# A change to a kernel

A Trainium2 kernel in Tile. Each change is traced through the code before it is run; then its result is given, and at the end why.

## The inputs

From the reference program:

~~~python
D_MODEL = 1024
BATCH = 1
SEQ = 2048
DEPTH = 1
D_MIX = D_MODEL
HEAD_DIM = 64
N_Q_HEADS = 8
N_KV_HEADS = 2
Q_PER_KV = N_Q_HEADS // N_KV_HEADS
D_ATTN = N_Q_HEADS * HEAD_DIM
D_CONV = D_MIX - D_ATTN
CONV_WIDTH = 31
WINDOW = 128
BLOCK = 128
N_BUCKETS = 32
MAX_EXACT = N_BUCKETS // 2
MAX_DISTANCE = 128
D_FF = int(math.ceil(8 * D_MODEL / 3 / 256) * 256)
EPS = 1e-6
D_Q = N_Q_HEADS * HEAD_DIM
D_KV = N_KV_HEADS * HEAD_DIM
D_IN = D_Q + 2 * D_KV + 2 * D_CONV
kernel_name = "hymba_conformer_swa_sink_hybrid"
_drawn_inputs = setup_inputs
def setup_inputs(seed: int = 0) -> dict:
    key = jax.random.key(seed)
    ks = jax.random.split(key, 20)
    f = jnp.float32
    nrm = lambda k, shp, sc: jax.random.normal(k, shp, f) * sc
    gain = lambda k, n: 1.0 + 0.05 * jax.random.normal(k, (n,), f)
    return {
        "x": jax.random.normal(ks[0], (BATCH, SEQ, D_MODEL), f),
        "mix_pre_g": gain(ks[1], D_MODEL),
        "mix_post_g": gain(ks[2], D_MODEL),
        "ffn_pre_g": gain(ks[3], D_MODEL),
        "ffn_post_g": gain(ks[4], D_MODEL),
        "w_in": nrm(ks[5], (D_MODEL, D_IN), D_MODEL ** -0.5),
        "conv_dw": nrm(ks[6], (CONV_WIDTH, D_CONV), CONV_WIDTH ** -0.5),
        "conv_dw_b": nrm(ks[7], (D_CONV,), 0.02),
        "conv_ln_g": gain(ks[8], D_CONV),
        "conv_ln_b": nrm(ks[9], (D_CONV,), 0.02),
        "w_conv_pw": nrm(ks[10], (D_CONV, D_CONV), D_CONV ** -0.5),
        "attn_sinks": nrm(ks[11], (N_Q_HEADS,), 0.5),
        "rel_bias": nrm(ks[12], (N_BUCKETS, N_Q_HEADS), 0.5),
        "w_out": nrm(ks[13], (D_MIX, D_MODEL), D_MIX ** -0.5),
        "w_gate": nrm(ks[14], (D_MODEL, D_FF), D_MODEL ** -0.5),
        "w_up": nrm(ks[15], (D_MODEL, D_FF), D_MODEL ** -0.5),
        "w_down": nrm(ks[16], (D_FF, D_MODEL), D_FF ** -0.5),
    }
def setup_inputs(seed=0):
    import zlib
    import numpy as np
    out = dict(_drawn_inputs(seed))
    spreads = {}
    factors = {'conv_ln_b': 3.676, 'attn_sinks': 8.0}
    for name, (base, spread) in spreads.items():
        noise = np.random.default_rng([zlib.crc32(name.encode()), seed]).standard_normal(out[name].shape)
        drawn = base * np.exp(spread * noise) if base else spread * noise
        out[name] = __import__('jax').numpy.asarray(drawn.astype(out[name].dtype))
    for name, factor in factors.items():
        out[name] = (out[name] * factor).astype(out[name].dtype)
    return out
~~~

## The kernel

This version passes the check below. Parts that the changes do not touch are left out, as marked.

~~~python
import math
from contextlib import ExitStack
import numpy as np
import concourse.bacc as bacc
import concourse.bass as bass
import concourse.tile as tile
from concourse import bass_utils, mybir
from concourse._compat import with_exitstack
from concourse.masks import make_identity
F32 = mybir.dt.float32
F32R = mybir.dt.float32r
BF16 = mybir.dt.bfloat16
I8 = mybir.dt.int8
I32 = mybir.dt.int32
AF = mybir.ActivationFunctionType
ALU = mybir.AluOpType
PSUM = bass.MemoryType.PSUM
DRAM = bass.MemoryType.DRAM
S = 2048
D = 1024
DFF = 2816
P = 128
T = 512
NT = S // T
KC = D // P
NF = DFF // P
TAPS = 31
HALO = TAPS - 1
EPS = 1e-6
NEG = -1e30
@with_exitstack
def layer_kernel(ctx, tc, x, xT, cols, rows, sinks, relb, onehot, w_in, w_four, w_pw, w_out, w_gate, w_up, w_down, out):
    nc = tc.nc
    ctx.enter_context(nc.allow_non_contiguous_dma(reason="broadcast and skewed constant loads"))
    cst = ctx.enter_context(tc.tile_pool(name="cst", bufs=1))
    sb = ctx.enter_context(tc.tile_pool(name="sb", bufs=1))
    ps = ctx.enter_context(tc.tile_pool(name="ps", bufs=1, space=PSUM))
    dr = ctx.enter_context(tc.tile_pool(name="dr", bufs=1, space=DRAM))
    uid = [0]
    lab = ["X0"]
    def nm(s):
        uid[0] += 1
        return f"{s}@{lab[0]}_{uid[0]}"
    BUFS = dict(x=4, p=4, wx=1, gb=2, hl=8, ql=4, chl=5, mid=4, mb=2, fa=4, at=2, fc=3, glu=2, g2=1, y2=1, yt=1, raw=2, w=6, vd=2)
    def t_(tag, shape, dt=F32):
        return sb.tile(list(shape), dt, tag=tag, name=nm(tag), bufs=BUFS[tag])
    def f4(tag, shape=(P, D)):
        return t_(tag, shape)
    def f2(tag, shape=(P, T)):
        return t_(tag, shape)
    def hl(tag):
        return t_(tag, (P, 2, T), F32R)
    def sm(n, dt=F32):
        kind = "A" if lab[0][0] == "G" else lab[0][0]
        return sb.tile([P, 8], dt, tag="sm" + kind, name=nm("sm"), bufs={"C": 8, "W": 4}.get(kind, 16))[:, 0:n]
    def bank(tag, bufs):
        return ps.tile([P, T], F32, tag=tag, name=nm(tag), bufs=bufs)
    mm = lambda: bank("mm", 4)
    tr = lambda: bank("tr", 3)
    ct = lambda: bank("ct", 1)
# ... lines 61 to 63 left out
    def dve(op):
        def emit(*args, **kw):
# ... lines 66 to 68 left out
            elif pace["main"] is not None and pace["main"] is not pace["tied"]:
                tc.add_manual_dep(
# ... lines 71 to 84 left out
    def mat(*args, **kw):
        r = nc.tensor.matmul(*args, **kw)
        if not inlane[0]:
            lead_pe[0] = r
        return r
    def tied(r):
        if lead_pe[0] is not None and lead_pe[0] is not r:
            after_first(lead_pe[0], r)
        return r
    later = []
    def defer(n, emit):
        later.append([n, emit])
    def run_later():
        for item in later:
            item[0] -= 1
        while later and later[0][0] <= 0:
            later.pop(0)[1]()
    def split_w(raw, tag, low=None, made=False, on_pool=True):
        w = tag if not isinstance(tag, str) else hl(tag)
        if made:
            nc.sync.dma_start(w[:, 1].bitcast(F32), low)
        act(w[:, 0], raw, AF.Copy)
        if not made:
            (ptt if on_pool else vtt)(w[:, 1], raw, w[:, 0].bitcast(F32), ALU.subtract)
            if low is not None:
                (nc.gpsimd if on_pool or lab[0][0] == "W" else nc.sync).dma_start(low, w[:, 1].bitcast(F32))
        return w
    def weight(src, low, made, raw=None, on_pool=True):
        if raw is None:
            raw = t_("raw", (P, 2, T))
            nc.sync.dma_start(raw, src)
        return [split_w(raw[:, n], "w", low[n], made, on_pool) for n in range(2)]
    def kweight(u, made, raw=None):
        hs = weight(w_in[u].rearrange("p (a b) -> p a b", a=2), lo_in[u], made, raw, False)
        return [(hs[k // 4][:, 0, (k % 4) * P : (k % 4 + 1) * P], hs[k // 4][:, 1, (k % 4) * P : (k % 4 + 1) * P]) for k in range(KC)]
    def rsqrt(ssq, n, mean_over, beside_taps=True):
        v = sm(n)
        y = sm(n)
        t = sm(n)
        vts(v, ssq, 1.0 / mean_over, EPS, ALU.mult, ALU.add)
        vts(y.bitcast(I32), v.bitcast(I32), 1, None, ALU.logical_shift_right)
        vts(y.bitcast(I32), y.bitcast(I32), -1, 0x5F3759DF, ALU.mult, ALU.add)
        for _ in range(3):
            if beside_taps:
                ptt(t, y, y, ALU.mult)
                ptt(t, t, v, ALU.mult)
                nc.gpsimd.tensor_scalar(t, t, -0.5, 1.5, ALU.mult, ALU.add)
                ptt(y, t, y, ALU.mult)
            else:
                vtt(t, y, y, ALU.mult)
                stt(t, v, -0.5, t, ALU.mult, ALU.mult)
                stt(y, t, 1.5, y, ALU.add, ALU.mult)
        return y
    def rsqrt_one(a, b, behind):
        v, y, w, vs = (sm(1) for _ in range(4))
        first = stt(v, a, EPS, b, ALU.add, ALU.add)
        if behind is not None:
            after_first(behind, first)
        vts(y.bitcast(I32), v.bitcast(I32), 1, None, ALU.logical_shift_right)
        vts(y.bitcast(I32), y.bitcast(I32), -1, 0x5F3759DF, ALU.mult, ALU.add)
        vts(vs, v, -(2.0**-13), None, ALU.mult)
        for f, d in ((v, -3.0), (v, -12.0), (vs, 3 * 2.0**-5)):
            stt(w, y, f, y, ALU.mult, ALU.mult)
            stt(y, w, d, y, ALU.add, ALU.mult)
        return y
    def after_first(first, r, how=mybir.DependencyClass.NoSync):
        tc.add_manual_dep(
            r.ins,
            first.ins.name,
            mybir.DependencyInfo(how, mybir.DependencyReason.DATA),
            reason="order",
        )
    def three(o, pairs, first=True, last=True):
        n = 3 * len(pairs)
        i = 0
        for (sh, sl), (mh, ml) in pairs:
            for a, b in ((sh, mh), (sh, ml), (sl, mh)):
                mat(o, a, b, start=first and i == 0, stop=last and i == n - 1)
                i += 1
    lo_in = dr.tile([2 * KC - 2, 2, P, T], F32, name="lo_in")
    lo_out = dr.tile([2, KC, P, T], F32, name="lo_out")
    ident = cst.tile([P, P], F32, name="ident")
    make_identity(nc, ident)
    NCOL = cols.shape[1]
    colt = cst.tile([P, NCOL], F32, name="colt")
    nc.sync.dma_start(colt, cols)
    junk = cst.tile([P, D], BF16, name="junk")
# ... lines 172 to 182 left out
    ones = cst.tile([P, 1], F32, name="ones")
# ... lines 184 to 192 left out
    lnh = cst.tile([P, 8], F32, name="lnh")
    vts(lnh, colt[:, 20:28], 0.5, None, ALU.mult)
    snk = cst.tile([P, 8], F32, name="snk")
    nc.sync.dma_start(snk, sinks.partition_broadcast(P))
    nsnk = cst.tile([P, 8], F32, name="nsnk")
    vts(nsnk, snk, -1.0, None, ALU.mult)
    mixT = dr.tile([KC, P, S], F32, name="mixT")
    h_scr = dr.tile([S, D], F32, name="h_scr")
    w_join = dr.tile([4, P, D], F32, name="w_join")
    neg = cst.tile([P, 1], F32, name="neg")
    nc.vector.memset(neg, NEG)
    upper = cst.tile([P, P], I8, name="upper")
# ... lines 205 to 208 left out
    kz = cst.tile([P, 2, P + T], F32R, name="kz")
    nc.gpsimd.memset(kz[:, :, 0:P].bitcast(F32), 0.0)
    vtok = cst.tile([P, 5, P], F32, name="vtok")
    glu_scr = dr.tile([4, P, S], F32, name="glu_scr")
    hn_scr = dr.tile([S, D], F32, name="hn_scr")
    y_scr = dr.tile([4, P, S], F32, name="y_scr")
# ... lines 215 to 217 left out
    def load_x(t):
        lab[0] = f"A{t}"
        xs = []
        for i in range(4):
            xt = f4("x", (P, 2, T))
            nc.sync.dma_start(xt, xT[2 * i : 2 * i + 2, :, t * T : (t + 1) * T].rearrange("c p t -> p c t"))
            xs.append(xt)
        started.add(f"x{t}")
        return [xs]
    rn = {}
    def row_norms(ts, tag):
        lab[0] = f"A{ts[0]}"
        n = 4 * len(ts)
        ssq = sm(n)
        for i in range(n):
            xt = f4(tag)
            r0 = ts[0] * T + i * P
            nc.sync.dma_start(xt, x[r0 : r0 + P])
            act(junk, xt, AF.Square, accum_out=ssq[:, i : i + 1])
        r = rsqrt(ssq, n, D)
        for j, t in enumerate(ts):
            rn[t] = r[:, 4 * j : 4 * j + 4]
    def sum_squares(t, xs):
        lab[0] = f"A{t}"
        acc = f2("gb")
        for i in range(4):
            sq = f4("wx", (P, 2, T))
            act(sq, xs[i], AF.Square)
            for j in range(2):
                if i == 0 and j == 0:
                    continue
                vtt(acc, sq[:, 0] if i == 0 else acc, sq[:, j], ALU.add)
        return acc
    def norm_x(t, xs, acc):
        lab[0] = f"A{t}"
        bank_of = mm if t else ct
# ... lines 254 to 287 left out
    def stage_a(t, hn, done_with, hooks, post=None):
        L = f"A{t}"
        lab[0] = L
        rb = None
        def proj(u, bank_of=mm):
            raw = None
            if post and u in (6, 7):
                if u == 6:
                    early_raw.append(t_("yt", (P, 2, 2, T)))
                raw = early_raw[0][:, u - 6]
                nc.sync.dma_start(raw, w_in[u].rearrange("p (a b) -> p a b", a=2))
            w = kweight(u, t > 0, raw)
            o = bank_of()
            for k in range(KC):
                three(o, [(w[k], (hn[k][:, 0], hn[k][:, 1]))], k == 0, k == KC - 1)
            return o
# ... lines 304 to 325 left out
        def step(u):
            if u in hooks:
                hooks[u]()
            lab[0] = L
# ... lines 330 to 411 left out
    def stage_b(t):
        L = f"B{t}"
        q = qs[t]
        def freed(r):
            done_.append(r)
# ... lines 417 to 474 left out
        def back(b):
# ... lines 476 to 482 left out
            for g in range(2):
# ... lines 484 to 488 left out
                for i in range(4):
                    nc.tensor.transpose(o[:, i * P : (i + 1) * P], pr[:, 4 * g + i], ident)
                freed(act(pg[:, 1], o, AF.Copy))
                if not first:
# ... lines 493 to 500 left out
                    )
                pt.append(pg)
                yield 0.9
            yield YP
            lab[0] = L
            o = tr()
            lead = None
            for kb in (1,) if first else (0, 1):
                for g in (1, 0):
                    sl = slice(64 * g, 64 * g + 64)
                    r = mat(o[sl], vtok[:, b + 1, sl] if kb else vd[:, sl], pt[g][:, kb], start=first or kb == 0, stop=kb == 1)
                    if lead is None:
                        lead = r
                        pq = tc.cur_priority
# ... lines 515 to 525 left out
        live = {}
        def scores():
            for b in range(4):
                yield from front(b)
                if 0 < b < 3:
                    yield from back(b - 1)
        def rest():
            yield from back(2)
            yield YC
            yield from back(3)
        return scores(), rest()
    def conv_in(t, c):
        n = T if t < 2 else 2 * T
        g = (t_("glu", (P, 544)) if t < 2 else t_("g2", (P, HALO + 2 * T)))[:, 0 : HALO + n]
        if t == 0:
            nc.vector.memset(g[:, 0:HALO], 0.0)
            nc.sync.dma_start(g[:, HALO:], glu_scr[c, :, 0:T])
        else:
            nc.sync.dma_start(g, glu_scr[c, :, t * T - HALO : t * T + n])
        y = f2("fc") if t < 2 and c % 2 else t_("y2", (P, 2 * T))[:, 0:n]
        vts(y, g[:, 0:n], dwh[:, c, 0:1], dwb[:, c : c + 1], ALU.mult, ALU.add)
        return g, y
    def turner(yts, ycs, bank_of):
        def turn(c):
            b = bank_of()
            for s in range(4):
                nc.tensor.transpose(b[:, s * P : (s + 1) * P], ycs[c][:, s * P : (s + 1) * P], ident)
            n = 4 // len(yts)
            for i, yt in enumerate(yts):
                act(yt[:, :, c * P : (c + 1) * P], b[:, i * n * P : (i + 1) * n * P].rearrange("p (s c) -> p s c", c=P), AF.Copy)
        return turn
    def stage_taps(t):
        L = f"C{t}"
        n = T if t < 2 else 2 * T
        for c in range(4):
            while f"g{t if t < 2 else 3}{c}" not in started:
                yield None
            lab[0] = L
            g, y = conv_in(t, c)
            for j in range(1, TAPS):
                stt(y, g[:, j : j + n], dwh[:, c, j : j + 1], y, ALU.mult, ALU.add)
                yield 0.68 if t < 2 else 1.28
                lab[0] = L
            nc.sync.dma_start(y_scr[c, :, t * T : t * T + n], y)
            yield 0.68
    def stage_tail(t, bank_of=ct, sink=None, held=lambda c: False):
        L = f"C{t}"
        lab[0] = L
        if sink:
            yts = [t_("mid", (P, 2, 4 * P)) for _ in range(2)]
        else:
            yts = [t_("yt", (P, 4, 4 * P))]
        ycs = []
        turn = turner(yts, ycs, bank_of)
        ahead, step_, rest_, back_ = PACE[t > 1]
        def load(c):
            lab[0] = L
            if c < 4:
                ycs.append(f2("at" if sink else "fc"))
                nc.sync.dma_start(ycs[c], y_scr[c, :, t * T : (t + 1) * T])
        if ahead:
            load(0)
            yield ahead
        for c in range(4):
            load(c + 1 if ahead else c)
            turn(c)
            yield step_
        lab[0] = L
        rows_ = [yt[:, s] for yt in yts for s in range(yt.shape[1])]
        mv = sm(8).rearrange("p (s a) -> p s a", a=2)
        for s in range(4):
            st = sm(6)
            nc.vector.bn_stats(st, rows_[s])
            nc.vector.bn_aggr(mv[:, s], st)
        r = rsqrt(mv[:, :, 1], 4, 1.0, False)
        nmr = sm(4)
        stt(nmr, mv[:, :, 0], -1.0, r, ALU.mult, ALU.mult)
        yield rest_
        lab[0] = L
        for s in range(4):
            act(rows_[s], rows_[s], AF.Identity, scale=r[:, s : s + 1], bias=nmr[:, s : s + 1])
        for c in range(4):
            b = bank_of()
            for s in range(4):
                nc.tensor.transpose(b[:, s * P : (s + 1) * P], rows_[s][:, c * P : (c + 1) * P], ident)
            th = f2("fc")
            act(th, b, AF.Tanh, scale=lnh[:, c : c + 1], bias=lnh[:, 4 + c : 5 + c])
            v = f2("fc")
            act(v, b, AF.Identity, scale=ln_g[:, c : c + 1], bias=ln_b[:, c : c + 1])
            stt(v, th, 1.0, v, ALU.add, ALU.mult)
            nc.sync.dma_start(mixT[4 + c, :, t * T : (t + 1) * T], v)
            started.add(f"v{t}{c}")
            while held(c):
                yield None
            if sink:
                sink(c, v)
            yield back_
            lab[0] = L
    spare = []
    def spare_tile():
        if not spare:
            spare.append(t_("mb", (P, 2, T)))
        return spare[0]
    def stage_join():
# ... lines 630 to 633 left out
        def load(i):
            if i < len(srcs):
                lab[0] = "J0"
                raws[i] = spare_tile() if i % 2 else f4("wx", (P, 2, T))
                nc.sync.dma_start(raws[i], srcs[i])
        load(0)
# ... lines 640 to 642 left out
        for k in range(4):
            for n in range(2):
                lab[0] = "J0"
                right.append(split_w(raws[k][:, n], "mid" if k < 2 else "chl", on_pool=False))
            yield JS
            load(k + 2)
            yield JS
        for mp in range(2):
# ... lines 651 to 654 left out
            for m in range(2):
                for n in range(2):
                    lab[0] = "J0"
                    o = ct()
                    three(o, [((left[m][:, 0, k], left[m][:, 1, k]), (right[2 * k + n][:, 0], right[2 * k + n][:, 1])) for k in range(4)])
                    z = f2("fa")
# ... lines 661 to 665 left out
    def stage_x():
        lab[0] = "X0"
        rel = cst.tile([32, 8], F32, name="rel")
# ... lines 669 to 675 left out
        b_scr = dr.tile([8, 2 * P], F32, name="b_scr")
# ... lines 677 to 695 left out
    def ss(s):
        return slice((s % 4) * P, (s % 4 + 1) * P)
    def block_half(acc, units, n, first, L, bank_of, s0=0):
        cs = slice(n * T, (n + 1) * T)
        for i in range(len(acc)):
            s = i + s0
            lab[0] = L
            o = bank_of()
            three(o, [((a[s // 4][:, 0, ss(s)], a[s // 4][:, 1, ss(s)]), (w[:, 0], w[:, 1])) for a, w in units])
            if first:
                act(acc[i][:, cs], o, AF.Copy)
            else:
                vtt(acc[i][:, cs], acc[i][:, cs], o, ALU.add)
            yield 0.65 * len(units)
    def load_gb(row):
        gb = []
        for n in range(2):
            t = f2("gb")
            nc.sync.dma_start(t, rows[row, n * T : (n + 1) * T].partition_broadcast(P))
            gb.append(t)
        return gb
    def post_scale(acc, gb, r):
        for n in range(2):
            cs = slice(n * T, (n + 1) * T)
            tied(stt(acc[:, cs], acc[:, cs], r, gb[n], ALU.mult, ALU.mult))
    def stage_w(w, spill, G, atag, htag, mtag, bank_of, norm=None):
        L = f"W{w}"
        lab[0] = L
        acc = [f4(atag) for _ in range(4)]
        def operand(m):
            a = hl(htag)
            act(a[:, 0], m, AF.Copy)
            vtt(a[:, 1], m, a[:, 0].bitcast(F32), ALU.subtract)
            return [a]
        def acts(gi, ms=None):
            return [operand(m) for m in ms or load(gi)]
        stage = spare_tile() if w == 1 else None
        def load(gi):
            ms = []
            pair_ = stage if w else t_("wx", (P, 2, T)) if gi == 0 else None
            for c in range(G * gi, G * gi + G):
                ms.append(pair_[:, c % 2] if pair_ is not None else f2(mtag))
                nc.sync.dma_start(ms[-1], mixT[c, :, w * T : (w + 1) * T])
            return ms
# ... lines 740 to 744 left out
        for gi in range(KC // G):
            aa = nxt
            for n in range(2):
                lab[0] = L
                more = gi + 1 < KC // G
                if n == 0 and more:
                    if G * gi + G == 4:
                        ld.until(f"C{w}")
                        lab[0] = L
                    rows_next = load(gi + 1)
# ... lines 755 to 757 left out
                ws = weight(src[:, :, n * T : (n + 1) * T].rearrange("c p t -> p c t"),
                            lo_out[n, 2 * gi : 2 * gi + 2], w > 0, on_pool=False)
                yield from block_half(acc, list(zip(aa, ws)), n, gi == 0, L, bank_of)
        last = norm_w(w, spill, acc, mtag)
        if norm:
            norm(last)
        else:
            yield from last
    def row_sums(ws, ma):
        n0, n1 = [slice(w * T, (w + 1) * T) for w in ws]
        def sums(c, a22):
            lab[0] = f"W{ws[0]}"
            a, b = [t_("chl", (P, 2, T)) for _ in range(2)]
            nc.sync.dma_start(a, mixT[c::4, :, n0].rearrange("j p t -> p j t"))
            nc.sync.dma_start(b[:, 0], mixT[c, :, n1])
            (a11, a12), (a21, s3) = [(t[:, 0], t[:, 1]) for t in (a, b)]
            for to, o, p_, op, q_ in ((1, s3, a11, ALU.subtract, a21), (2, a21, a21, ALU.add, a22),
                                      (0, a11, a21, ALU.subtract, a11), (3, a12, a12, ALU.subtract, a11)):
                vtt(o, p_, q_, op)
                nc.sync.dma_start(ma[to, c], o)
        return sums
    def stage_v(ws, ma, mb_, accs, gbs):
        L = f"W{ws[0]}"
# ... lines 781 to 783 left out
        steps = [(ty, c) for ty in range(7) for c in range(4)]
        rawa, rawb, opsd = {}, {}, {}
        def left(ty, c):
            if ty < 2:
                return mixT[4 * ty + c : 4 * ty + c + 2, :, cols_[0]]
            if ty == 4:
                return mixT[4 + c : 6 + c, :, cols_[1]]
            return ma[{2: 0, 3: 1, 5: 2, 6: 3}[ty], c : c + 2]
        def right(ty, c):
            if ty in (0, 1, 6):
                return (w_join if ty else w_out)[c : c + 2, :, n1 if ty == 6 else n0]
            return mb_[{2: 1, 3: 2, 4: 3, 5: 0}[ty], c : c + 2]
        def load(h):
            if 2 * h < len(steps):
                lab[0] = L
                rb = t_("raw", (P, 2, T))
                nc.sync.dma_start(rb, right(*steps[2 * h]).rearrange("j p t -> p j t"))
                ra = (t_("g2", (P, HALO + 2 * T)) if h % 2 else t_("y2", (P, 2 * T)))[:, 0 : 2 * T].rearrange("p (j t) -> p j t", j=2)
                nc.sync.dma_start(ra, left(*steps[2 * h]).rearrange("j p t -> p j t"))
                for j in range(2):
                    rawa[2 * h + j], rawb[2 * h + j] = ra[:, j], rb[:, j]
        def split(i):
            if i < len(steps):
                lab[0] = L
                b = split_f(rawb[i], hl("w"))
                lo(rawb.pop(i), b, False)
                a = split_f(rawa[i], hl("ql"))
                lo(rawa.pop(i), a, False)
                opsd[i] = a, b
        def after(ty, b):
            lab[0] = L
            o = banks[b]
            (c11, c12), (c21, c22) = [(acc[b][:, n0], acc[b][:, n1]) for acc in accs]
            u1, u2 = c21, c12
            if ty == 0:
                act(u1, o, AF.Copy)
            elif ty == 1:
                nc.vector.tensor_copy(c11, o)
                act(o, u1, AF.Copy)
            elif ty == 2:
# ... lines 824 to 830 left out
                vtt(c22, c22, o, ALU.add)
            else:
                act(c12, o, AF.Copy)
        def begin():
            load(0)
            load(1)
            yield 8.0
            for i in range(3):
                split(i)
                yield 1.0
        def go():
            load(2)
            yield 3.0
            lab[0] = L
            banks.extend([tr(), tr(), tr(), ct()])
            for acc, tag in zip(accs, ("mid", "chl")):
                acc += [f4(tag) for _ in range(4)]
            for i, (ty, c) in enumerate(steps):
                split(i + 3)
                if i % 2 == 0:
                    load(i // 2 + 3)
                if i == len(steps) - 4:
                    lab[0] = L
                    gbs.extend(load_gb(0))
                for b in range(4):
                    lab[0] = L
                    a, w = opsd[i]
                    ah, al = a[:, 0, ss(b)], a[:, 1, ss(b)]
                    for z, (p_, q_) in enumerate(((ah, w[:, 0]), (ah, w[:, 1]), (al, w[:, 0]))):
                        mat(banks[b], p_, q_, start=i == 0 and z == 0, stop=c == 3 and z == 2, skip_group_check=True)
                    if c == 3:
                        after(ty, b)
                    yield 0.69
                del opsd[i]
        return begin(), go()
    def norm_w(w, spill, acc, mtag, gb=None):
        L = f"W{w}"
        lab[0] = L
        gb = gb or load_gb(0)
        ssq = sm(4)
        xts = []
        if w > 1:
            for s in range(4):
                xts.append(f4("w"))
                nc.sync.dma_start(xts[s], x[w * T + s * P : w * T + (s + 1) * P])
        for s in range(4):
            act(junk, acc[s], AF.Square, accum_out=ssq[:, s : s + 1])
            yield 0.5
            lab[0] = L
        r = rsqrt(ssq, 4, D, False)
        yield 3
        lab[0] = L
        ssq2 = sm(4)
        for s in range(4):
            lab[0] = L
            post_scale(acc[s], gb, r[:, s : s + 1])
            r0 = w * T + s * P
            if xts:
                vtt(acc[s], xts[s], acc[s], ALU.add)
            elif s == (2 if mtag == "fa" else 0):
                xt = f4("wx")
                nc.sync.dma_start(xt, x[r0 : r0 + P])
                vtt(acc[s], xt, acc[s], ALU.add)
            else:
                for n in range(2):
                    cs = slice(n * T, (n + 1) * T)
                    xt = f2(mtag if s == 1 else "fa")
                    nc.sync.dma_start(xt, x[r0 : r0 + P, cs])
                    vtt(acc[s][:, cs], xt, acc[s][:, cs], ALU.add)
            nc.sync.dma_start(h_scr[r0 : r0 + P], acc[s])
            act(junk, acc[s], AF.Square, accum_out=ssq2[:, s : s + 1])
            if s == 2:
                flags.add("root")
            yield 5.0 if w < 2 else 3.5
        lab[0] = L
        r2 = rsqrt(ssq2, 4, D, False)
        yield 3
        flags.discard("root")
        lab[0] = L
        for s in range(4):
            act(acc[s], acc[s], AF.Copy, scale=r2[:, s : s + 1])
        if spill:
            yield 2.0
            lab[0] = L
            for s in range(4):
                r0 = w * T + s * P
                nc.sync.dma_start(hn_scr[r0 : r0 + P], acc[s])
        yield 0.1
        hns[w] = acc
    hns = {}
    def load_cols(w, k, tag):
        t = f2(tag, (P, 4, P))
        nc.sync.dma_start(t, hn_scr[w * T : (w + 1) * T, k * P : (k + 1) * P].rearrange("(s p) c -> p s c", p=P))
        return t
    def split_f(x, w):
        act(w[:, 0], x, AF.Copy)
        return w
    def lo(x, w, on_pool):
        (ptt if on_pool else vtt)(w[:, 1], x, w[:, 0].bitcast(F32), ALU.subtract)
    OPTAG = {
        0: dict(B11=["x"] * 4, B21=["hl"] * 4, T1=["mid", "mid", "mb", "mb"], T2=["ql"] * 4, T3=["p"] * 4,
                T4=["yt", "yt", "mid", "mid"], B22=["hl"] * 4),
        2: dict(B11=["ql"] * 4, B21=["mid"] * 4, T1=["hl"] * 4, T2=["hl"] * 4, T3=["x"] * 4,
                T4=["yt", "yt", "mb", "mb"], B22=["p"] * 4),
    }
    COLTAG = {0: ["fc", "at", "fc", "at"], 2: ["fc", "at", "fc", "at"]}
    def turned(w, k, bank_of, tag):
        c = load_cols(w, k, tag)
        b = bank_of()
        for s in range(4):
            nc.tensor.transpose(b[:, s * P : (s + 1) * P], c[:, s], ident)
        return b
    def op_tile(ws, ops, n, k, spare):
        tag = OPTAG[ws[0]][n][k]
        if tag == "yt":
            if "yt" not in spare:
                spare["yt"] = t_("yt", (P, 2, 2, T), F32R)
            w = spare["yt"][:, k]
        else:
            w = hl(tag)
        ops.setdefault(n, []).append(w)
        return w
    def stage_h_plain(ws, ops, n, off):
        L = f"H{ws[0]}"
        for k in range(4):
            lab[0] = L
            b = turned(ws[0], k + off, tr if ws[0] else ct, COLTAG[ws[0]][k] if ws[0] else "fa")
            u = (t_("g2", (P, HALO + 2 * T)) if k % 2 else t_("y2", (P, 2 * T)))[:, 0:T] if ws[0] else t_("chl", (P, 2, T))[:, 0]
            act(u, b, AF.Copy, scale=g_ffn[:, k + off : k + off + 1])
            nc.scalar.dma_start(hT[ws[0] // 2][k + off], u)
            o = op_tile(ws, ops, n, k, {})
            act(o[:, 0], u, AF.Copy)
            lo(u, o, False)
            yield 2.0
    def stage_h_sums(ws, ops):
        L = f"H{ws[0]}"
        spare = {}
        for k in range(4):
            lab[0] = L
            ct_ = COLTAG[ws[0]]
            g1, g2 = g_ffn[:, k : k + 1], g_ffn[:, k + 4 : k + 5]
            own = t_("chl", (P, 2, T))
            nc.sync.dma_start(own, hT[ws[0] // 2][k :: 4].rearrange("j p t -> p j t"))
            own = own[:, 0], own[:, 1]
            b12 = turned(ws[1], k, tr, ct_[2])
            b22 = turned(ws[1], k + 4, tr, ct_[3])
            r = t_("chl", (P, 2, T))
            t = t_("chl", (P, 2, T))
            act(r[:, 1], b12, AF.Copy, scale=g1)
            b = op_tile(ws, ops, "B22", k, spare)
            act(b[:, 0], b22, AF.Copy, scale=g2)
            yield 1.5
            lab[0] = L
            stt(r[:, 0], b12, g1, own[0], ALU.mult, ALU.subtract)
            stt(t[:, 0], b22, g2, r[:, 0], ALU.mult, ALU.subtract)
            stt(r[:, 1], b22, g2, r[:, 1], ALU.mult, ALU.subtract)
            stt(b[:, 1], b22, g2, b[:, 0].bitcast(F32), ALU.mult, ALU.subtract)
            vtt(t[:, 1], own[1], t[:, 0], ALU.subtract)
            yield 3
            for n, x in (("T1", r[:, 0]), ("T2", t[:, 0]), ("T3", r[:, 1]), ("T4", t[:, 1])):
                lab[0] = L
                o = op_tile(ws, ops, n, k, spare)
                act(o[:, 0], x, AF.Copy)
                lo(x, o, False)
                yield 0.8
    STEPS = [("A", "A11", "B11"), ("C", "S1", "T1"), ("B", "S2", "T2"), ("A", "A12", "B21"),
             ("B", "S3", "T3"), ("C", "S4", "B22"), ("B", "A22", "T4")]
    MATS = [(src, pr) for pr in range(NF // 2) for src in (w_gate, w_up)]
    def product(o, w, op, first):
        n = 0
        for k in range(4):
            ks = slice(k * P, (k + 1) * P)
            for a, b in ((0, 0), (0, 1), (1, 0)):
                mat(o, w[:, a, ks], op[k][:, b], start=first and n == 0, stop=n == 11, skip_group_check=not first)
                n += 1
    def stage_pre(ws, ops, mid, keep):
        PRE, two = PRES[ws[0]], TWO[ws[0]]
        L = f"F{ws[0]}"
# ... lines 1009 to 1012 left out
        def load(q):
            if q < len(seq) and q % 2 == 0:
                lab[0] = L
                m, half = seq[q]
                raw = t_("raw", (P, 2, T))
                for j in range(2):
                    src, pr = MATS[m + j]
                    nc.sync.dma_start(raw[:, j], src[2 * pr][:, half * T : (half + 1) * T])
                    raws[q + j] = raw[:, j]
        def stored(q):
            return q == len(seq) or q < len(seq) and seq[q][1] and seq[q][0] < two
        def fetch(q):
            if stored(q):
                lab[0] = L
                kept[q] = f2("gb")
                nc.sync.dma_start(kept[q], keep[seq[q][0] if q < len(seq) else 0])
        def split(q):
            if q < len(seq):
                lab[0] = L
                raw = raws.pop(q)
                wops[q] = split_f(raw, hl("w"))
                lo(raw, wops[q], False)
        def seed(q):
            if q < len(seq) and stored(q):
                lab[0] = L
                seeded[seq[q][0]] = mm()
                act(seeded[seq[q][0]], kept.pop(q), AF.Copy)
# ... lines 1040 to 1074 left out
    def stage_p1(ws, ops, mid, keep):
        PRE = PRES[ws[0]]
        L = f"F{ws[0]}"
# ... lines 1078 to 1082 left out
        def loads(m):
            if m < len(MATS):
                lab[0] = L
                src, pr = MATS[m]
                r0 = t_("raw", (P, 2, T))
                nc.sync.dma_start(r0, src[2 * pr].rearrange("p (a b) -> p a b", a=2))
                r1 = t_("chl", (P, 2, T))
                nc.sync.dma_start(r1, src[2 * pr + 1].rearrange("p (a b) -> p a b", a=2))
                raws[m] = dict(A11=r0[:, 0], A12=r0[:, 1], A21=r1[:, 0], A22=r1[:, 1])
        def sums(m):
            if m < len(MATS):
                lab[0] = L
                r = raws[m]
                s12 = t_("chl", (P, 2, T))
                r["S1"], r["S2"] = s12[:, 0], s12[:, 1]
                vtt(r["S1"], r["A21"], r["A22"], ALU.add)
                vtt(r["S2"], r["S1"], r["A11"], ALU.subtract)
                s34 = t_("chl", (P, 2, T))
                r["S3"], r["S4"] = s34[:, 0], s34[:, 1]
                vtt(r["S3"], r["A11"], r["A21"], ALU.subtract)
                vtt(r["S4"], r["A12"], r["S2"], ALU.subtract)
        wops = {}
        kept = {}
        def split(q):
            if q < len(todo):
                m, j, i, n = todo[q]
                lab[0] = L
                wops[q] = split_f(raws[m][STEPS[i][1]], hl("w"))
                lo(raws[m][STEPS[i][1]], wops[q], ws[0] and i in POOL_LO)
        def fetch(m):
            if m < PRE:
                lab[0] = L
                kept[m] = t_("glu", (P, 544))[:, 0:T]
                nc.sync.dma_start(kept[m], keep[m])
# ... lines 1117 to 1206 left out
    def quarters(lo_, hi_):
        return [w[:, n * T : (n + 1) * T] for w in (lo_, hi_) for n in range(2)]
    def finish(L, gb, jobs, pool=True):
        lab[0] = L
        n_ = len(jobs)
        ssq = sm(4)
        for j, (rows_, halves) in enumerate(jobs):
# ... lines 1214 to 1220 left out
        for j, (rows_, halves) in enumerate(jobs):
# ... lines 1222 to 1229 left out
    def stage_p2(ws, am, td, last=False):
        L = f"G{ws[0]}"
# ... lines 1232 to 1235 left out
        rawa, rawb, opsd = {}, {}, {}
        LAST = 6 if last else 0
        nn = len(steps) - LAST
        def source(ty, pr):
            if ty in (0, 1, 6):
                n = ty == 6
                return w_down[2 * pr + (ty > 0), :, n * T : (n + 1) * T]
            return td[{2: 1, 3: 2, 4: 3, 5: 0}[ty], pr]
# ... lines 1244 to 1261 left out
        def split(i):
            if i < len(steps):
                lab[0] = L
                b = split_f(rawb[i], hl(("ql" if i >= len(steps) - 4 else "w") if last else "hl"))
                lo(rawb.pop(i), b, False)
                if last and i == len(steps) - 2:
                    rest.append(t_("yt", (P, 2, 2, T), F32R))
                a = split_f(rawa[i], rest[0][:, i % 2] if last and i >= len(steps) - 2 else hl("hl"))
                lo(rawa.pop(i), a, False)
                opsd[i] = a, b
        def chain(i, b, start, stop):
            a, w = opsd[i]
            ah, al = a[:, 0, ss(b)], a[:, 1, ss(b)]
            for z, (p_, q_) in enumerate(((ah, w[:, 0]), (ah, w[:, 1]), (al, w[:, 0]))):
                mat(banks[b], p_, q_, start=start and z == 0, stop=stop and z == 2, skip_group_check=True)
        kept = {}
        def home(name, tag, b):
            if (name, b // 2) not in kept:
                kept[name, b // 2] = f4(tag, (P, 2, T))
            return kept[name, b // 2][:, b % 2]
        def copy(b, o, src):
            if b % 2:
                act(o, src, AF.Copy)
            else:
                nc.vector.tensor_copy(o, src)
        sse = sm(4) if last else None
        gbs = []
        def rows_of(b, odd):
            r0 = ws[odd] * T + b * P
            return slice(r0, r0 + P)
        def scale_even(h):
            for b in (2 * h, 2 * h + 1):
                lab[0] = L
                c = home("c11", "x", b)
                act(junk[:, 0:T], c, AF.Square, scale=D**-0.5, accum_out=sse[:, b : b + 1])
                ptt(c, c, gbs[0], ALU.mult)
                yield 4.0
# ... lines 1299 to 1336 left out
        N = 3 if last else 2
# ... lines 1338 to 1382 left out
    clk = [0.0]
    def since(lane, name, dt):
        return name in lane.done and clk[0] >= lane.done[name] + dt
    class Lane:
        def __init__(self, rate, lag):
            self.lag = lag
            self.rate = rate
            self.rates = {}
            self.items = []
            self.credit = 0.0
            self.done = {}
            self.hold = lambda: False
        def add(self, name, gen, needs=None):
            self.items.append((name, gen, needs))
        def pump(self, dt):
# ... lines 1398 to 1400 left out
            while self.items and self.credit > 0:
# ... lines 1402 to 1418 left out
                inlane[0] = False
        def until(self, name):
            while name not in self.done:
                assert self.items, name
                n, gen, needs = self.items[0]
                assert not needs or needs(), n
                was = inlane[0]
                inlane[0] = True
                for c in gen:
                    assert c is not None
                inlane[0] = was
                self.done[n] = clk[0]
                self.items.pop(0)
    RC0, RC1, RC2, RC3, RW0, RW, RB, LC = 0.7, 1.1, 0.35, 0.9, 1.7, 1.25, 0.8, 100
    TAPS0 = 6
    NWARM = 9
    FILL = (1, 1, 1, 0, 0, 0, 0, 0)
    CS = 10
    YC = 3
    YP = 1.5
    PACE = (0, 0.5, 12, 2), (9.0, 2.5, 14, 3.5)
    RT = 0.47
    NS = 12
    AHEAD = 3
    PRES = {0: 20, 2: 16}
    TWO = {0: 0, 2: 0}
    POOL_LO = (3, 6)
    PRE_S0, PRE_S2 = 22, 16
    H1, H2, H3, H4 = 0, 4, 7, 11
    NH = 24
    EARLY = 12
    JL, JS = 10, 2
    lb = Lane(RB, 0)
    lc = Lane(RC0, LC)
    lw = Lane(RW0, 0)
    lf = Lane(1.2, 0)
    lh = Lane(1.2, 0)
# ... lines 1456 to 1458 left out
    lh.rates = {"N1": 1.2, "S0": 0.9, "B11.2": 0.8, "S2": 0.9}
    lc.rates = {"T0": RC0, "T1": RC1, "T2": RC2}
    lw.rates = {"W0": RW0, "V0": 2.0, "C2": 1.0, "V": RW}
    ld.rates = {"C3": 1.0}
    def run(gen):
        for c in gen:
            clk[0] += c
            for lane in lanes:
                lane.pump(c)
    def mark(gen, name):
        for c in gen:
            yield c
            started.add(name)
    lb.add("X", stage_x(), lambda: "x1" in started)
    lw.add("W0", stage_w(0, True, 2, "x", "hl", "fa", mm), lambda: "A3" in started and "J" in ld.done)
    TGA = [["hl"] * 8, ["mid"] * 4 + ["chl"] * 4, ["hl"] * 8, ["mid"] * 4 + ["hl"] * 4]
    xa = {}
    warm = ct()
    for _ in range(NWARM):
        mat(warm[:, 0:P], ident, ident, start=True, stop=True)
    hn_a = {0: split_x(0, x0, None, range(KC))}
    for t in range(3):
        lc.add(f"T{t}", stage_taps(t))
    ld.add("J", stage_join(), lambda: "A2" in started)
    for t in range(2):
        ld.add(f"C{t}", stage_tail(t), lambda t=t: since(lc, f"T{t}", CS))
    for t in range(NT):
        hooks = {}
        if t + 1 < NT:
            def h1(t=t + 1):
                xa[t] = load_x(t)
            def h3(t=t + 1):
                xa[t][2] = next(xa[t][2])
            def h4(t=t + 1):
                hn_a[t] = split_x(t, xa[t][0], xa[t][2], range(4))
            def pair_of(i, t=t + 1):
                hn_a.setdefault(t, [])
                hn_a[t] += split_x(t, xa[t][0], xa[t][2], range(2 * i, 2 * i + 2))
            def h0(t=t + 1):
                row_norms([t] if t == 1 else [2, 3], "p" if t == 1 else "hl")
            def h2(t=t + 1):
                xa[t] += [rn[t], norm_x(t, xa[t][0], rn[t])]
                next(xa[t][2])
# ... lines 1502 to 1507 left out
            if t < 2:
                hooks.update({(9 if t == 0 else 8) + i: lambda i=i, f=pair_of: f(i) for i in range(4)})
        run(mark(stage_a(t, hn_a[t], (lambda n: lb.until(f"{n}{t-1}")) if t else (lambda n: None), hooks,
                         None if t else norm_x(0, x0, sum_squares(0, x0))), f"A{t}"))
        for n, part in zip((f"S{t}", f"B{t}"), stage_b(t)):
            lb.add(n, part)
        if t == 2:
            hn_a[t + 1] += split_x(t + 1, xa[t + 1][0], xa[t + 1][2], range(4, KC))
    lw.until("W0")
    mids = [dr.tile([7, NF // 2, P, T], F32, name=f"mids{i}") for i in range(2)]
    hT = [dr.tile([KC, P, T], F32, name=f"hT{i}") for i in range(2)]
    td = dr.tile([4, NF // 2, P, T], F32, name="td")
    keeps = [dr.tile([PRES[2 * i], P, T], F32, name=f"keeps{i}") for i in range(2)]
    ws, ops = (0, 1), {}
    for n, off in (("B11", 0), ("B21", 4)):
        lh.add(n + ".0", stage_h_plain(ws, ops, n, off), lambda: since(lw, "W0", NH))
    run(stage_w(1, True, 2, "mid", "hl", "fc", mm, norm=lambda g: lh.add("N1", g)))
    lc.rates["T2"] = RC3
    lc.hold = lambda: "root" in flags or f"P0.{PRE_S0}" in started and "S0" not in lh.done
    lh.add("S0", stage_h_sums(ws, ops), lambda: f"P0.{PRE_S0}" in started and "B3" in lb.done)
    run(stage_pre(ws, ops, mids[0], keeps[0]))
    vs = [dr.tile([4, 4, P, T], F32, name=f"vs{i}") for i in range(2)]
    todo = [(quarters(w_down[2 * i], w_down[2 * i + 1]), td, i) for i in range(NF // 2)]
    todo += [(quarters(w_out[i], w_join[i]), vs[1], i) for i in range(4)]
    lt.add("TS", stage_tsums(todo, "G0"))
    lc.rates["T2"] = RC2
    run(stage_p1(ws, ops, mids[0], keeps[0]))
    lt.until("TS")
    ws, ops = (2, 3), {}
    accs, gbv = ([], []), []
    over = lambda: since(lc, "T2", CS)
    v0, v1 = stage_v(ws, *vs, accs, gbv)
    lw.add("V0", v0, over)
    lw.add("C2", stage_tail(2))
    ld.add("C3", stage_tail(3, tr, row_sums(ws, vs[0]), lambda c: f"v2{c}" not in started), over)
    lw.add("V", v1, lambda: "C3" in ld.done)
    for w in ws:
        lw.add(f"N{w}", norm_w(w, True, accs[w - 2], None, gbv))
    lh.add("B11.2", stage_h_plain(ws, ops, "B11", 0), lambda: since(lw, "N2", NS))
    lh.add("B21.2", stage_h_plain(ws, ops, "B21", 4))
    run(stage_p2((0, 1), mids[0], td))
    lw.until("N3")
    lh.add("S2", stage_h_sums(ws, ops), lambda: f"P2.{PRE_S2}" in started and since(lw, "N3", NS))
    run(stage_pre(ws, ops, mids[1], keeps[1]))
    lf.until("E0.3")
    run(stage_p1(ws, ops, mids[1], keeps[1]))
    run(stage_p2(ws, mids[1], td, True))
def _bucket_onehot():
    d = np.arange(P)
    df = np.maximum(d, 1).astype(np.float32)
    large = 16 + (np.log(df / np.float32(16)) / np.float32(math.log(8)) * np.float32(16)).astype(np.int32)
    bucket = np.where(d < 16, d, np.minimum(large, 31))
    oh = np.zeros((32, 2 * P), np.float32)
    i = np.arange(2 * P - 1)
    oh[bucket[(P - 1 - i) % P], i] = 1.0
    return oh
def kernel(x, mix_pre_g, mix_post_g, ffn_pre_g, ffn_post_g, w_in, conv_dw, conv_dw_b,
           conv_ln_g, conv_ln_b, w_conv_pw, attn_sinks, rel_bias, w_out,
           w_gate, w_up, w_down):
    f = lambda a: np.asarray(a)
    cc = np.ascontiguousarray
    col = lambda a, n: f(a).reshape(n, P).T
    cols = cc(np.concatenate([
        col(mix_pre_g, 8), col(ffn_pre_g, 8), col(conv_dw_b, 4), col(conv_ln_g, 4), col(conv_ln_b, 4),
# ... lines 1572 to 1577 left out
    units += [512 + ar, 640 + ar]
    pair = lambda i: np.concatenate([64 * i + np.arange(64), 64 * (4 + i) + np.arange(64)])
    units += [pair(i) for i in range(4)]
    wi = f(w_in)[:, np.concatenate(units)]
    def kblocks(w):
        n = w.shape[1] // P
        return cc(w.reshape(-1, P, n, P).transpose(2, 1, 0, 3).reshape(n, P, -1))
# ... lines 1585 to 1603 left out
    aps = [nc.dram_tensor(n, a.shape, F32, kind="ExternalInput").ap() for n, a in args]
    out = nc.dram_tensor("out", (S, D), F32, kind="ExternalOutput").ap()
    with tile.TileContext(nc, schedule_with_timeline_sim=True) as tc:
        layer_kernel(tc, *aps, out)
    nc.finalize()
# ... lines 1609 to 1611 left out
~~~

## The check

Each version is built for the chip and then run in the instruction-level simulator with its race detector on. The run must end, and the outputs must be finite and agree with the reference within bounds. A version can fail by a data race, a semaphore race, a deadlock, NaN or inf, wrong values, a read of memory that it has not written, or a refusal by the build. The simulator fills memory that was never written with NaN and refuses most reads of bytes that still belong to an earlier tile. Tile gives a tile its slot at its first write; tiles of one tag take their slots in the order in which the code first writes them, while other ready work may be reordered; a deadlock over slots is found when the kernel is built.

## Change 1, to the kernel above

~~~diff
--- before.py
+++ after.py
@@ -805,7 +805,7 @@
         def split(i):
             if i < len(steps):
                 lab[0] = L
-                b = split_f(rawb[i], hl("w"))
+                b = split_f(rawb[i], hl("mid"))
                 lo(rawb.pop(i), b, False)
                 a = split_f(rawa[i], hl("ql"))
                 lo(rawa.pop(i), a, False)
@@ -843,7 +843,7 @@
             yield 3.0
             lab[0] = L
             banks.extend([tr(), tr(), tr(), ct()])
-            for acc, tag in zip(accs, ("mid", "chl")):
+            for acc, tag in zip(accs, ("w", "chl")):
                 acc += [f4(tag) for _ in range(4)]
             for i, (ty, c) in enumerate(steps):
                 split(i + 3)
@@ -869,10 +869,12 @@
         gb = gb or load_gb(0)
         ssq = sm(4)
         xts = []
-        if w > 1:
-            for s in range(4):
-                xts.append(f4("w"))
+        def row(s):
+            if w > 1 and s < 4:
+                xts.append(f4("w" if w == 2 and s > 1 else "raw"))
                 nc.sync.dma_start(xts[s], x[w * T + s * P : w * T + (s + 1) * P])
+        for s in range(4 if w == 2 else 2):
+            row(s)
         for s in range(4):
             act(junk, acc[s], AF.Square, accum_out=ssq[:, s : s + 1])
             yield 0.5
@@ -887,6 +889,7 @@
             r0 = w * T + s * P
             if xts:
                 vtt(acc[s], xts[s], acc[s], ALU.add)
+                row(len(xts))
             elif s == (2 if mtag == "fa" else 0):
                 xt = f4("wx")
                 nc.sync.dma_start(xt, x[r0 : r0 + P])
@@ -901,7 +904,7 @@
             act(junk, acc[s], AF.Square, accum_out=ssq2[:, s : s + 1])
             if s == 2:
                 flags.add("root")
-            yield 5.0 if w < 2 else 3.5
+            yield 3.5 if w == 2 else 5.0
         lab[0] = L
         r2 = rsqrt(ssq2, 4, D, False)
         yield 3
@@ -934,11 +937,11 @@
                 T4=["yt", "yt", "mb", "mb"], B22=["p"] * 4),
     }
     COLTAG = {0: ["fc", "at", "fc", "at"], 2: ["fc", "at", "fc", "at"]}
-    def turned(w, k, bank_of, tag):
-        c = load_cols(w, k, tag)
+    def turned(w, k, bank_of, tag, rows_=None):
+        c = load_cols(w, k, tag) if rows_ is None else None
         b = bank_of()
         for s in range(4):
-            nc.tensor.transpose(b[:, s * P : (s + 1) * P], c[:, s], ident)
+            nc.tensor.transpose(b[:, s * P : (s + 1) * P], c[:, s] if c is not None else rows_[s][:, k * P : (k + 1) * P], ident)
         return b
     def op_tile(ws, ops, n, k, spare):
         tag = OPTAG[ws[0]][n][k]
@@ -954,7 +957,7 @@
         L = f"H{ws[0]}"
         for k in range(4):
             lab[0] = L
-            b = turned(ws[0], k + off, tr if ws[0] else ct, COLTAG[ws[0]][k] if ws[0] else "fa")
+            b = turned(ws[0], k + off, tr if ws[0] else ct, "fa", hns[ws[0]] if ws[0] else None)
             u = (t_("g2", (P, HALO + 2 * T)) if k % 2 else t_("y2", (P, 2 * T)))[:, 0:T] if ws[0] else t_("chl", (P, 2, T))[:, 0]
             act(u, b, AF.Copy, scale=g_ffn[:, k + off : k + off + 1])
             nc.scalar.dma_start(hT[ws[0] // 2][k + off], u)
@@ -1542,11 +1545,12 @@
     ld.add("C3", stage_tail(3, tr, row_sums(ws, vs[0]), lambda c: f"v2{c}" not in started), over)
     lw.add("V", v1, lambda: "C3" in ld.done)
     for w in ws:
-        lw.add(f"N{w}", norm_w(w, True, accs[w - 2], None, gbv))
-    lh.add("B11.2", stage_h_plain(ws, ops, "B11", 0), lambda: since(lw, "N2", NS))
+        lw.add(f"N{w}", norm_w(w, w == 3, accs[w - 2], None, gbv))
+    lh.add("B11.2", stage_h_plain(ws, ops, "B11", 0), lambda: since(lw, "N2", 1))
     lh.add("B21.2", stage_h_plain(ws, ops, "B21", 4))
     run(stage_p2((0, 1), mids[0], td))
     lw.until("N3")
+    lh.until("B21.2")
     lh.add("S2", stage_h_sums(ws, ops), lambda: f"P2.{PRE_S2}" in started and since(lw, "N3", NS))
     run(stage_pre(ws, ops, mids[1], keeps[1]))
     lf.until("E0.3")
~~~

### Trace

1. The diff, hunk by hunk.
 - `stage_v.split`: the right operand `b` moves from tag `w` (6 slots) to `mid` (4 slots), shape `(P, 2, T)`, 4 KiB per partition.
 - `stage_v.go`: the accumulators of window 2 move from `mid` to `w`, four `f4` tiles; window 3 stays in `chl`.
 - `norm_w`: `row(s)` loads x rows into `raw` (2 slots), or into `w` for rows 2 and 3 of window 2; window 3 loads rows 2 and 3 inside the loop.
 - `norm_w` yield: 5.0 for every window but 2. Only emission pacing.
 - `turned` / `stage_h_plain`: for `ws[0] == 2` the transposes read `hns[2]` in SBUF, not `hn_scr` in DRAM.
 - Tail: N2 no longer spills, B11.2 may start 1 after N2, and `lh.until("B21.2")` is added before S2.

2. Shapes and space. `BUFS` is unchanged, and tiles of `w`, `mid` and `raw` are all 4 KiB per partition ((2,512) or 1024 words of 4 bytes). No growth is visible, so no space question opens.

3. `row` by hand. Window 2: rows 0 to 3 go to `raw, raw, w, w`; in the loop `row(4)` fails `s < 4`. Window 3: rows 0 and 1 go to `raw`; after row 0's add `row(2)`, after row 1's add `row(3)`, after row 2's add `row(4)` does nothing. The third `raw` tile needs row 0's tile free, and its last reader `vtt(acc[s], xts[s], acc[s], ALU.add)` stands just before. Windows 0 and 1 leave `xts` empty and take the old branch. The indices hold.

4. Is `hns[2]` filled before `turned` reads `rows_[s][:, k * P : (k + 1) * P]`? `hns[w] = acc` is executed at the end of `norm_w`, and B11.2 requires `since(lw, "N2", 1)`, which needs N2 finished. `acc[s]` is [128, 1024] F32, and k + off reaches 7, columns 896 to 1023. The scaled value comes from `act(acc[s], acc[s], AF.Copy, scale=...)`, and Tile orders its reader. In S2, `turned(ws[1], ...)` is window 3, which still spills (`w == 3`). Both reads have writers.

5. Slots of `w` while window 2 lives. Four accumulators plus xts 2 and 3 make 6 of 6. The non-last `stage_p2.split` uses `hl`, not `w`. The next printed `w` writers are in `stage_pre`, emitted after `lh.until("B21.2")`, so the last readers of the four accumulators are emitted before them. Parts of `stage_p2` are left out. Nothing printed overfills `w`.

6. Slots of `mid` inside `go`. `split(i + 3)` puts operand i + 3 beside i, i + 1 and i + 2: four of four at the first trip (0 to 3), at i = 14 (14 to 17) and towards the end (24 to 27). Operand 4 takes operand 0's slot after its matmuls, which are emitted just before it. Taken alone, `go` fits.

7. Who else writes `mid` before `go`? `stage_tail` with a sink: `yts = [t_("mid", (P, 2, 4 * P)) for _ in range(2)]`. C3 is `stage_tail(3, tr, row_sums(...))`, so it has a sink and needs two `mid` tiles. C2 has no sink and uses `yt`. The T1 and T4 operands of windows 0 and 1 (two `mid` each) are read in `stage_p1`, which is emitted before V0 and C3 are added, so those can be given back.

8. What does V0 hold meanwhile? `begin` runs `split(0)`, `split(1)`, `split(2)`: three `mid` tiles. Their readers are the `mat(banks[b], ...)` calls of `go`, lane item V, added with `lambda: "C3" in ld.done`. So all of C3 is emitted before any reader of these three. Demand across C3 is 3 + 2 = 5 tiles for 4 slots.

9. Which is written first? Both items wait on the same `over`. V0 yields 8.0 before its first split, at rate 2.0: about 4 clock units, and the third split at about 5. C3 takes `PACE[True]` = (9.0, 2.5, 14, 3.5): it loads, yields 9.0 at rate 1.0, and only then calls `turn(0)`, the first write of `yts`, at about 9. The body of `pump` is partly left out, but the names and rates are printed. Order in tag `mid`: b0, b1, b2, yts[0], yts[1].

10. Can yts[1] get a slot? `turn(0)` writes `yts[0]` and then `yts[1]` from one `tr` bank. yts[0] takes the fourth slot. yts[1] needs one of b0, b1, b2 or yts[0] released.
 - yts[0] is released after the second set of transposes of its rows. Those follow `act(rows_[s], ..., scale=r...)`, and `r` comes from `mv` of all four rows, two of which lie in yts[1]. It cannot go first.
 - b0 is released after its matmuls into banks 0 to 3.

11. Could the matmuls of b0 run ahead of C3, as their data (`mixT` chunk 0, `w_out`) does not come from C3? Their targets are `banks.extend([tr(), tr(), tr(), ct()])`. `tr` has 3 slots, and C3 writes eight `tr` banks first: four in `turn`, four in the later loop over c. Tiles of a tag are first written in code order, so banks[0] follows all eight. The later four wait for `r`, hence for yts[1]; and turn(0)'s own bank stays held until the `act` into yts[1] has read it. Reordering does not release b0.

12. The cycle closes: yts[1] waits for b0's slot; b0 waits for banks[0]; banks[0] waits for C3's later transposes; those wait for yts[1]. Before the change, b0 to b2 sat in `w`, and `mid` held only the two `yts` during C3, with the accumulators written to `mid` after them; the change removes that separation. Had C3's `yts` come first, the third split would merely have waited for C3, but the printed paces put it later by several units.

13. Remaining place: `raw` in `norm_w` shares two slots with `stage_v.load` and any left-out user; its readers are emitted promptly in what is printed, and no second cycle shows.

14. Weighing. Races are unlikely since Tile places the waits, and the new reads of `hns[2]` have writers. The fault met first is the slot cycle over `mid` between V0's operands and C3's `yts`, independent of data and found when the kernel is scheduled. The only open point is the unseen part of `pump`. The forecast is a deadlock at build.

Verdict before the run: it deadlocks (chance of passing: 8 in 100).

### Result

The version deadlocked.

~~~text
DeadlockException: Deadlock detected!
Tile wx@G0_2031_11983 (needed by I-11984, InstDMACopy from kernel.py::1226) is waiting for a slot of tag 'wx' of pool 'sb' (bufs=1); all of that tag's slots are held by wx@G0_2030_11973.
Tile raw@W2_1733_10121 (needed by I-10122, InstDMACopy from kernel.py::800) is waiting for a slot of tag 'raw' of pool 'sb' (bufs=2); all of that tag's slots are held by raw@W2_1572_9389, raw@W2_1713_10079.
Tile mid@C3_1575_9394 (needed by I-9452, InstActivation from kernel.py::555) is waiting for a slot of tag 'mid' of pool 'sb' (bufs=4); all of that tag's slots are held by mid@C3_1574_9393, mid@W2_1577_9403, mid@W2_1579_9412, mid@W2_1581_9418.
Tile tr@C3_1603_9527 (needed by I-9528, InstMatmult from kernel.py::552) is waiting for a slot of tag 'tr' of pool 'ps' (bufs=3); all of that tag's slots are held by tr@C3_1590_9446, tr@C3_1594_9470, tr@C3_1600_9502.
If the tiles on a line above must be live at the same time, raise bufs= for their tag or give some of them another tag.
  line 1610, in kernel: with tile.TileContext(nc, schedule_with_timeline_sim=True) as tc:
~~~

## Trying a fix

Steps 7 to 12 found this fault. `mid@C3_1575` is yts[1]; its line's holders are `mid@C3_1574`, yts[0], and `mid@W2_1577`, `1579` and `1581`, the right operands of `begin`. The `tr` line shows C3 stuck. The first three operands need slots outside `mid`.

~~~diff
--- before.py
+++ after.py
@@ -806,5 +806,5 @@
             if i < len(steps):
                 lab[0] = L
-                b = split_f(rawb[i], hl("mid"))
+                b = split_f(rawb[i], hl("w" if i < 3 else "mid"))
                 lo(rawb.pop(i), b, False)
                 a = split_f(rawa[i], hl("ql"))
~~~

During C3, `mid` holds only the two yts; operand 3 and later ones are written in `go`, after C3. Tag `w` holds three early operands, whose matmuls precede the window 2 accumulators' first write, so those four and two x rows fill six slots without overlap. The `raw` wait should end once operand 3 is split. The left-out lines behind the `wx` wait, and a second fault among the longer-lived accumulators, remain the risk; a pass is likelier than not. Chance of passing: 77 in 100.

The patched version passed the check.

The pass confirms that the `mid` cycle is gone and that the `raw` and `wx` waits ended with it; the patched version was not run on a chip. The patch cures the fault and gives up only the move of three operands to `mid`. "The first three operands need slots outside `mid`" is too strict: by the printed counts five tiles met four slots, so moving one of the three operands, or moving `yts`, would also break the cycle. No hunk was tested alone.

## Why change 1 failed

The rule, which the message states, is that a tile waits while all slots of its tag are held. It decides the case because the readers that would free those slots queue behind the waiting tile, through the banks of tag `tr`.

Before the change, the early operands were in `w` and C3's `yts` in `mid`, and the accumulators were written to `mid` only after C3.

On a chip. The build stops while the instructions are being ordered, so no program exists and nothing reaches a chip.

The trace in hindsight. The forecast was right. Steps 8 to 11 decided it, and they hold. The message's holders match step 9's order and settle the doubt of step 14 over the left-out part of `pump`. Step 11 notes that turn(0)'s bank stays held until the `act` into `yts[1]`; the message shows this for three banks, so the stop comes already at the fourth turn. Step 5 rested partly on left-out lines of `stage_p2`; the patched version, which keeps the accumulators in `w`, supports it. Step 12's case of `yts` written first was not run.

To carry over. When a change moves tiles that a later lane item reads into another tag, count what the item running in between takes from that tag, and check whether anything keeps the readers behind that item; here it was their PSUM banks, which queue behind that item's.
